# A change to a kernel

A Trainium2 kernel in raw Bass. Each change is traced through the code before it is run; then its result is given, and at the end why.

## The inputs

From the reference program:

~~~python
D_MODEL = 1024
BATCH = 1
SEQ = 1024
DEPTH = 1
D_CONV_A = D_MODEL
D_CONV_B = D_MODEL
K_SHORT = 3
K_CONF = 31
D_IN = 3 * D_CONV_A + 2 * D_CONV_B + 2 * D_MODEL
N_GROUPS = 4
EXPERTS_PER_GROUP = 8
N_EXPERTS = N_GROUPS * EXPERTS_PER_GROUP
TOP_K = 2
D_EXPERT = D_MODEL // 2
BLOCK_ROWS = 128
RMS_EPS = 1e-6
LN_EPS = 1e-5
kernel_name = "hybrid_shortconv_conformer_hmoe_block"
_drawn_inputs = setup_inputs
def setup_inputs(seed: int = 0) -> dict:
    key = jax.random.key(seed)
    ks = jax.random.split(key, 24)
    D, L = D_MODEL, DEPTH
    def nrm(k, shape, scale):
        return jax.random.normal(k, shape, jnp.float32) * scale
    return {
        "x": nrm(ks[0], (BATCH, SEQ, D), 1.0),
        "c": nrm(ks[1], (BATCH, D), 1.0),
        "w_ada": nrm(ks[2], (L, D, 6 * D), 0.5 * D ** -0.5),
        "b_ada": nrm(ks[3], (L, 6 * D), 0.02),
        "g_norm1": 1.0 + nrm(ks[4], (L, D), 0.05),
        "w_in": nrm(ks[5], (L, D, D_IN), D ** -0.5),
        "conv_a": nrm(ks[6], (L, K_SHORT, D_CONV_A), K_SHORT ** -0.5),
        "w_a_out": nrm(ks[7], (L, D_CONV_A, D), D_CONV_A ** -0.5),
        "conv_b": nrm(ks[8], (L, K_CONF, D_CONV_B), K_CONF ** -0.5),
        "b_conv_b": nrm(ks[9], (L, D_CONV_B), 0.02),
        "ln_conv_g": 1.0 + nrm(ks[10], (L, D_CONV_B), 0.05),
        "ln_conv_b": nrm(ks[11], (L, D_CONV_B), 0.02),
        "w_b_out": nrm(ks[12], (L, D_CONV_B, D), D_CONV_B ** -0.5),
        "w_o": nrm(ks[13], (L, D, D), D ** -0.5),
        "g_norm2": 1.0 + nrm(ks[14], (L, D), 0.05),
        "w_router_g": nrm(ks[15], (L, D, N_GROUPS), D ** -0.5),
        "b_router_g": nrm(ks[16], (L, N_GROUPS), 0.01),
        "w_router_e": nrm(ks[17], (L, D, N_EXPERTS), D ** -0.5),
        "b_router_e": nrm(ks[18], (L, N_EXPERTS), 0.01),
        "w_gate": nrm(ks[19], (L, N_EXPERTS, D, D_EXPERT), D ** -0.5),
        "w_up": nrm(ks[20], (L, N_EXPERTS, D, D_EXPERT), D ** -0.5),
        "w_down": nrm(ks[21], (L, N_EXPERTS, D_EXPERT, D), D_EXPERT ** -0.5),
        "g_final": 1.0 + nrm(ks[22], (D,), 0.05),
    }
def setup_inputs(seed=0):
    import zlib
    import numpy as np
    out = dict(_drawn_inputs(seed))
    spreads = {}
    factors = {'b_conv_b': 8.0,
     'ln_conv_g': 6.513,
     'ln_conv_b': 8.0,
     'g_norm2': 3.245,
     'b_router_g': 8.0,
     'b_router_e': 6.962}
    for name, (base, spread) in spreads.items():
        noise = np.random.default_rng([zlib.crc32(name.encode()), seed]).standard_normal(out[name].shape)
        drawn = base * np.exp(spread * noise) if base else spread * noise
        out[name] = __import__('jax').numpy.asarray(drawn.astype(out[name].dtype))
    for name, factor in factors.items():
        out[name] = (out[name] * factor).astype(out[name].dtype)
    return out
~~~

## The kernel

This version passes the check below. Parts that the changes do not touch are left out, as marked.

~~~python
from contextlib import ExitStack
import numpy as np
import concourse.bass as bass
from concourse import mybir
F32 = mybir.dt.float32
F32R = mybir.dt.float32r
I32 = mybir.dt.int32
ALU = mybir.AluOpType
ACT = mybir.ActivationFunctionType
AX_X = mybir.AxisListType.X
P = 128
RMS_EPS = 1e-6
# ... lines 13 to 31 left out
def slab_turn(n):
    j = n - 8 * NK
    slot = j % 3
    before = [8 * NK - 4, 8 * NK - 1, 8 * NK - 2][j] if j < 3 else n - 3
    return slot, 8 * W_PER_ROUND[slot] + j // 3, before
def encoder_block(nc, x, c, w_ada, b_ada, g_norm1, w_in, conv_a, w_a_out, conv_b, b_conv_b, ln_g, ln_b,
                  w_b_out, w_o, g_norm2, w_rg, b_rg, w_re, b_re, w_gate, w_up, w_down, g_final, out):
    S, D = x.shape
    KT = D // P
    NT = S // P
    H = S // 2
    KB, KA = conv_b.shape[0], conv_a.shape[0]
    PAD_B, PAD_A = KB // 2, KA // 2
    NG = w_rg.shape[1]
    NE = w_re.shape[1]
# ... lines 47 to 50 left out
    NBLK = PAIRS // P + NE
    NR = NG + NE
    assert D == S == 1024 and KT == 8 and NT == 8 and F == 512 and NBLK % 2 == 0
    with ExitStack() as ctx:
        base = (nc.sbuf_base + 63) // 64 * 64
        def at(name, offset, shape, dtype):
            return nc.alloc_sbuf_tensor_at(name, shape, dtype, offset=base + offset)
        T4 = 4 * D
        oA, oAl, oB, oBl = 0, 8 * T4, 16 * T4, 24 * T4
        oW = 32 * T4
# ... lines 61 to 84 left out
        w_raw = at("w_raw", oW, [P, 3, KT * P], F32)
        w_hi = at("w_hi", oW + 3 * T4, [P, 3, KT * P], F32R)
        w_lo = at("w_lo", oW + 6 * T4, [P, 3, KT * P], F32R)
        wo_buf = [at(f"wo_raw{i}", oW + o * T4, [P, D], F32) for i, o in enumerate((4, 7, 5, 8))]
        stream = at("stream", oS, [P, 4, D], F32)
        rows = at("rows", oR, [P, 4, D], F32)
        GT1, SH2, A2, GT2 = range(4)
        top = [oM]
        def small(name, shape, dtype=F32):
            n = int(np.prod(shape[1:])) * 4
            t = at(name, top[0], shape, dtype)
            top[0] += (n + 31) // 32 * 32
            return t
        glu_w = S + 2 * PAD_B
        glu = small("glu", [P, glu_w])
        s1 = at("s1", oM, [P, S], F32)
# ... lines 101 to 111 stand in the diff
        msq, root, newt = small("msq", [P, NT]), small("root", [P, NT]), small("newton", [P, NT])
        assert base + top[0] <= nc.sbuf_usable_end, (base + top[0], nc.sbuf_usable_end)
        junk3 = at("junk3", oW, [P, D], F32)
        h2 = at("h2", oW + T4, [P, 2, D], F32)
# ... lines 116 to 121 stand in the diff
        def rt(name, shape, dtype=F32):
            n = int(np.prod(shape[1:])) * 4
            t = at(name, ro[0], shape, dtype)
            ro[0] += (n + 31) // 32 * 32
            assert ro[0] <= oS + T4
# ... lines 127 to 160 left out
        idx_all = at("idx_all", oM + 1280, [P, NBLK + 2], I32)
# ... lines 162 to 174 left out
        xT_hi = at("xT_hi", oX, [P, 2, KT * P], F32R)
        xT_lo = at("xT_lo", oX + 2 * T4, [P, 2, KT * P], F32R)
        y_sb = at("y_sb", oX + 4 * T4, [P, 2, D], F32)
        xg = at("xg", oX + 6 * T4, [P, 2, D], F32)
        sg = at("sg", oX + 8 * T4, [P, F], F32)
        hid = at("hid", oX + 8 * T4 + 2048, [P, F], F32)
        y_last = at("y_last", 0, [P, D], F32)
        assert oX + 8 * T4 + 4096 <= oR
        f_x = [at("f_x0", 4 * 4 * C8, [P, 4, D], F32), at("f_x1", (NCH + 4) * 4 * C8, [P, 4, D], F32)]
        f_o = at("f_o", (2 * NCH + 4) * 4 * C8, [P, 4, D], F32)
        f_junk = at("f_junk", oX + 4 * T4, [P, D], F32)
        ps = ctx.enter_context(nc.psum_tensor("ps", [P, 4, S], F32))
        def dram(name, shape, dtype=F32):
            return nc.dram_tensor(name, shape, dtype, kind="Internal").ap()
        d_a = dram("d_short", [D, S])
        d_g = [dram("d_gate_a", [D, S]), dram("d_gate_b", [D, S])]
# ... lines 191 to 196 stand in the diff
        s_rows_in, s_g2_in, s_wr_in = sem("bias_rows_in"), sem("gfin_in"), sem("router_in")
        st_full = [sem(f"stream_full{i}") for i in range(4)]
# ... lines 199 to 209 left out
        s_conf, s_mean, s_cent, s_sq, s_var = sem("conf_ready"), sem("mean_ps"), sem("centred"), sem("squared"), sem("var_ps")
        s_ln, s_lsig, s_sw, s_bhi, s_blo = sem("ln_t"), sem("ln_sig"), sem("swish"), sem("conf_hi"), sem("conf_lo")
        ev2 = sem("evac_out")
        s_ma, sp_ma = sem("ma_ready"), sem("ma_spilled")
# ... lines 214 to 219 stand in the diff
                                                     sem("logits_ps"), sem("logits_sb"))
        s_exp, s_mask, s_rank, s_tab, s_pos = sem("exp_ready"), sem("mask_ready"), sem("rank_ps"), sem("tab_ready"), sem("pos_ready")
# ... lines 222 to 227 left out
        xg_full = [sem("xg_full0"), sem("xg_full1")]
        t_done, xThi, xTlo = sem("xT_done"), sem("xT_hi_done"), sem("xT_lo_done")
        sgd, hd, a_h = sem("sg_done"), sem("hid_done"), sem("hid_gated")
        ht_ps, ht_hi, ht_lo = sem("hT_ps"), sem("hT_hi_done"), sem("hT_lo_done")
        y_ev, y_st, h2_free, p_step, p_copy, moe_done = sem("y_evac"), sem("y_stored"), sem("h2_free"), sem("pool_step"), sem("pool_copy"), sem("moe_done")
# ... lines 233 to 250 left out
        M_WO = M_G2 + 1
        M_XR = M_WO + 1
        def tile(m):
            return stream[:, m % 4, :]
# ... lines 255 to 268 left out
        WO_SLAB = NK * KT + 2 * KT
# ... lines 270 to 273 left out
        def wait_wo(eng, k):
            if k < 3:
                slot, turn, _ = slab_turn(WO_SLAB + k)
                eng.wait_ge(wr_full[slot], 16 * (turn + 1))
# ... lines 278 to 282 left out
        def _(sp):
            def held(s, value):
                sp.wait_ge(s, value)
                sp.sem_inc(sp_step, 1)
# ... lines 287 to 294 left out
            sp.dma_start(rows[0:1, :, :], b_ada[2:6].unsqueeze(0)).then_inc(s_rows_in, 16)
            sp.wait_ge(s_cols, 2)
            with sp.Fori(0, KT) as ch:
                for kind in range(NK):
# ... lines 299 to 301 left out
                    if kind in (0, 2, 4, 5):
                        q = (0, 2, 4, 5).index(kind)
                        held(st_free[q], ch + M_ADA2 // 4)
                        sp.dma_start(stream[:, q, :], w_ada[bass.ds(ch * P, P), (2 + q) * D:(3 + q) * D]).then_inc(st_full[q], 16)
            def load_slab(n):
                slot, _, before = slab_turn(n)
                sp.wait_ge(w_lo_done, before + 1 + CREDIT_SLAB)
                sp.dma_start(raw3[:, slot], slab_out(n)).then_inc(wr_full[slot], 16)
# ... lines 310 to 314 left out
                load_tile(sp, M_A + k, d_a[k * P:(k + 1) * P, :])
            for j in range(KT):
# ... lines 317 to 322 stand in the diff
                sp.wait_ge(sp_ma, 16 * (j + 1))
                load_tile(sp, M_GB + 2 * j + 1, d_ma[j * P:(j + 1) * P, :])
                if j < KT - 3:
                    load_slab(n0 + KT + 3 + j)
                else:
                    k = j - (KT - 3)
                    slot, _, before = slab_turn(WO_SLAB + k)
                    sp.wait_ge(w_lo_done, before + 1 + CREDIT_SLAB)
                    sp.dma_start(wo_raw(k), w_o[k * P:(k + 1) * P, :]).then_inc(wr_full[slot], 16)
# ... lines 332 to 334 left out
            load_tile(sp, M_G2, g_norm2.partition_broadcast(P).rearrange("p a n -> p (a n)"))
            load_tile(sp, M_WO, w_o[(KT - 1) * P:KT * P, :])
            for i in range(NT):
                load_tile(sp, M_XR + i, x[i * P:(i + 1) * P, :])
                if i == 0:
                    sp.wait_ge(pe_slab, n0 + 2 * KT + CREDIT_SLAB)
                    sp.dma_start(w_r[:, :, 0:NG], w_rg.rearrange("(k p) n -> p k n", p=P)).then_inc(s_wr_in, 16)
                    sp.dma_start(w_r[:, :, NG:NR], w_re.rearrange("(k p) n -> p k n", p=P)).then_inc(s_wr_in, 16)
                    sp.dma_start(b_r[:, 0:NG], b_rg.partition_broadcast(P).rearrange("p a n -> p (a n)")).then_inc(s_wr_in, 16)
                    sp.dma_start(b_r[:, NG:NR], b_re.partition_broadcast(P).rearrange("p a n -> p (a n)")).then_inc(s_wr_in, 16)
            def load_gu(q, e):
                for part, w in ((0, w_gate), (1, w_up)):
                    dst = e_raw[:, q, part * D:(part + 1) * D].rearrange("p (k n) -> p k n", k=2)
                    src = w[bass.ds(e, 1), 2 * q * P:2 * (q + 1) * P, :].rearrange("a (p k) n -> p (a k) n", p=P)
                    sp.dma_start(dst, src).then_inc(e_full[q], 16)
# ... lines 350 to 365 left out
            with sp.Fori(0, NBLK) as b:
                with sp.If(b + 1 < n_blk):
# ... lines 368 to 372 left out
                    with sp.If(n_blk < b + 3):
                        for q in range(4):
                            sp.wait_ge(gu_lo, b * 4 + (4 + q + 1))
                            sp.sem_inc(e_full[q], 32)
# ... lines 377 to 381 left out
            for i in range(NT):
                sp.dma_start(f_x[i // 4][:, i % 4, :], d_x1[i * P:(i + 1) * P, :]).then_inc(x_full[i], 16)
                if i == 0:
                    sp.dma_start(rows[:, SH2, :], g_final.partition_broadcast(P).rearrange("p a n -> p (a n)")).then_inc(s_g2_in, 16)
# ... lines 386 to 391 left out
        def _(pool):
            g = nc.gpsimd
            steps = [0]
            def step(ins):
                steps[0] += 1
                ins.then_inc(s_fill, 1)
                pool.wait_ge(s_fill, steps[0])
            def held(s, value):
                pool.wait_ge(s, value)
                pool.sem_inc(p_step, 1)
# ... lines 402 to 406 left out
            g.memset(rows[:], 0.0).then_inc(s_const, 1)
            pool.wait_ge(s_const, 1)
            pool.wait_ge(s_a1, 1)
            for k in range(1, KT, 2):
                if k >= 3:
                    pool.wait_ge(s_hlo, k - 1)
                g.tensor_scalar(hsc[:, 1, :], xnT[:, k, :], a1[:, k:k + 1], modc[:, 0, k:k + 1], ALU.mult, ALU.add).then_inc(s_hp, 1)
# ... lines 414 to 417 left out
            def channel(ch):
                held(dve_evac, ch * 3 + (3 + CREDIT_DVE_EVAC))
                pool.dma_start(d_a[bass.ds(ch * P, P), :], conv_acc_a[:]).then_inc(sp_a, 16)
                for q in range(2):
                    held(act_evac, ch * 4 + (3 + q + CREDIT_ACT_EVAC))
                    pool.dma_start(d_g[q][bass.ds(ch * P, P), :], gate_st[:, q, :]).then_inc(sp_g[q], 16)
                for spilled, free in ((sp_a, a_free), (sp_g[0], g_free[0]), (sp_g[1], g_free[1])):
                    pool.wait_ge(spilled, ch * 16 + 16)
                    pool.sem_inc(free, 1)
            with pool.Fori(0, KT - 1) as ch:
# ... lines 428 to 430 left out
                g.tensor_tensor(running, running, conf[:, bass.ds(ch * S, S)], ALU.add).then_inc(s_csum, 1)
# ... lines 432 to 435 left out
            for j in range(KT):
# ... lines 437 to 439 left out
                pool.sem_inc(st_free[(M_GA + j) % 4], 1)
# ... lines 441 to 443 left out
            step(g.affine_select(out=tri[:], in_=ones[:], compare_op=ALU.is_gt, fill=0.0, base=0,
# ... lines 445 to 448 left out
            step(g.affine_select(out=tri_i[:], in_=ones[:], compare_op=ALU.is_ge, fill=0.0, base=0,
# ... lines 450 to 454 left out
            pool.sem_inc(s_const, 1)
            for i in range(NT):
                pool.wait_ge(s_x1, i + 1)
                pool.dma_start(d_x1[i * P:(i + 1) * P, :], tile(M_XR + i)).then_inc(sp_x1, 16)
# ... lines 459 to 464 stand in the diff
            step(g.memset(xg[:], 0.0))
            step(g.memset(idx_all[:, NBLK:], 2 * PAIRS))
            pool.wait_ge(s_pos, 1)
            def gather(slot, blk, n_copied):
                g.tensor_copy(g_idx[:, slot:slot + 1], idx_all[:, bass.ds(blk, 1)]).then_inc(p_copy, 1)
                held(p_copy, n_copied)
                g.indirect_dma_start(xg[:, slot, :], None, d_h2, bass.IndirectOffsetOnAxis(ap=g_idx[:, slot:slot + 1], axis=0),
                                     bounds_check=S - 1, oob_is_err=False).then_inc(xg_full[slot], 16)
            def scatter(rows_ap, idx_ap):
# ... lines 474 to 481 stand in the diff
            gather(1, 3, 4)
            g.tensor_copy(s_idx[:, 0:1], idx_all[:, 0:1]).then_inc(p_copy, 1)
            pool.wait_ge(p_copy, 5)
            pool.wait_ge(y_ev, 1 + CREDIT_Y)
            scatter(y_sb[:, 0, :], s_idx[:, 0:1])
            with pool.Fori(0, NBLK // 2 - 1) as pair:
                for s in range(2):
                    b = pair * 2 + (2 + s)
                    with pool.If(b < n_blk):
                        held(t_done, b + 1)
                        gather(s, b + 2, b * 2 + 2)
                        g.tensor_copy(s_idx[:, 1 - s:2 - s], idx_all[:, bass.ds(b - 1, 1)]).then_inc(p_copy, 1)
                        held(p_copy, b * 2 + 3)
                        pool.wait_ge(y_st, b * 16 - 16)
                        pool.sem_inc(y_free, 1)
                        held(y_ev, b + CREDIT_Y)
                        scatter(y_sb[:, 1 - s, :], s_idx[:, 1 - s:2 - s])
            g.tensor_copy(s_last[:], idx_all[:, bass.ds(n_blk - 1, 1)]).then_inc(p_copy, 1)
# ... lines 500 to 505 left out
            pool.sem_inc(moe_done, 1)
        @block.scalar
        def _(act):
# ... lines 509 to 514 left out
            for i in range(NT):
# ... lines 516 to 519 left out
                a.activation(xn[:, i, :], xn[:, i, :], ACT.Copy, scale=rstd[:, i:i + 1]).then_inc(s_xn, 1)
            act.sem_inc(act_evac, CREDIT_ACT_EVAC)
            for q in range(2):
                act.sem_inc(g_free[q], CREDIT_FREE)
            def split(n, slot, full, before):
                act.wait_ge(wr_full[slot], full)
                act.wait_ge(pe_slab, before)
                a.copy(w_hi[:, slot, :], w_raw[:, slot, :]).then_inc(w_hi_done, 1)
# ... lines 528 to 533 left out
            def channel(ch, last):
                for kind in range(NK):
# ... lines 536 to 542 left out
                    if name == "short_c":
                        act.wait_ge(dve_evac, ch * 3 + (2 - 3 + CREDIT_DVE_EVAC))
                        act.wait_ge(pe_slab, n_done)
                        a.copy(c_sb[:], src).then_inc(act_evac, 1)
                    if last and kind == NK - 1:
                        for k in range(KT):
# ... lines 549 to 553 left out
                            a.copy(A_hi[:, k, :], tile(M_A + k)).then_inc(s_ahi, 1)
# ... lines 555 to 567 left out
            def split2(n):
                if n < n0 + 2 * KT:
                    slot, turn, before = slab_turn(n)
# ... lines 571 to 580 left out
            def conf_hi(k):
                act.wait_ge(s_sw, k + 1)
                a.copy(B_hi[:, k, :], (s2 if k % 2 else ln_sw0)[:]).then_inc(s_bhi, 1)
            for j in range(KT):
                split2(n0 + j + 2)
                if j == 1:
                    for q in (GT1, SH2, A2, GT2):
                        act.wait_ge(s_bc, q + 1)
                        a.copy(rows[:, q, :], ps[:, 2 + q % 2, :]).then_inc(s_bcev, 1)
# ... lines 590 to 602 left out
            def wo_hi(k):
# ... lines 604 to 608 left out
                a.copy(B_hi[:, k, :], wo_raw(k)).then_inc(s_ohi, 1)
            for j in range(KT):
                if j == KT - 1:
                    for k in range(KT - 1):
                        wo_hi(k)
                act.wait_ge(s_m, j + 1)
# ... lines 615 to 632 stand in the diff
            a.activation(gsm[:, 5, :], gsm[:, 4, :], ACT.Exp).then_inc(s_exp, 1)
            a.activation(act_warm[:], ident[:, 0:1], ACT.Sigmoid).then_inc(s_warm, 1)
            def gu_split(q, full, before):
# ... lines 636 to 638 left out
                a.copy(e_hi[:, q, :], e_raw[:, q, :]).then_inc(gu_hi, 1)
            def d_split(q, full, before):
                act.wait_ge(e_full[4 + q], full)
# ... lines 642 to 650 stand in the diff
            def gate(par, value, before):
                act.wait_ge(gu_used, value)
# ... lines 653 to 655 left out
            for q in range(4):
                gu_split(q, 32, None)
# ... lines 658 to 664 stand in the diff
            gu_split(3, 64, 4)
            for q in range(2):
                d_split(q, 16, None)
            with act.Fori(0, NBLK // 2) as pair:
                for s in range(2):
                    b, par = pair * 2 + (1 + s), 1 - s
                    with act.If(b < n_blk):
                        x_hi(1 - par, b + 2)
# ... lines 673 to 686 left out
        def _(dve):
            v = nc.vector
            steps = [0]
            def step(ins):
                steps[0] += 1
                ins.then_inc(dv, 1)
                dve.wait_ge(dv, steps[0])
            def held(s, value):
                dve.wait_ge(s, value)
                dve.sem_inc(dve_held, 1)
# ... lines 697 to 701 left out
            dve.sem_inc(dve_evac, CREDIT_DVE_EVAC)
            dve.sem_inc(w_lo_done, CREDIT_SLAB)
            dve.sem_inc(a_free, CREDIT_FREE)
            dve.sem_inc(s_cols, 1)
            def split(slot, n_hi):
                dve.wait_ge(w_hi_done, n_hi)
                v.tensor_tensor(w_lo[:, slot, :], w_raw[:, slot, :], w_hi[:, slot, :].bitcast(F32), ALU.subtract).then_inc(w_lo_done, 1)
            def rms(stage, i):
                n = stage * NT + i + 1
                m, r, t = msq[:, i:i + 1], rstd[:, i:i + 1], newt[:, i:i + 1]
                v.tensor_scalar(m, ss[:, i:i + 1], 1.0 / D, RMS_EPS, ALU.mult, ALU.add).then_inc(s_msq, 1)
# ... lines 713 to 721 left out
            for i in range(NT):
# ... lines 723 to 726 left out
                for q in range(2):
# ... lines 728 to 735 left out
                    dve.sem_inc(st_free[m % 4], 1)
            dve.sem_inc(s_macc, 1)
# ... lines 738 to 744 left out
            dve.sem_inc(s_a1, 1)
# ... lines 746 to 750 left out
            def h_even(k):
                if k >= 2:
                    dve.wait_ge(s_hlo, k - 1)
                v.tensor_scalar(hsc[:, 0, :], xnT[:, k, :], a1[:, k:k + 1], modc[:, 0, k:k + 1], ALU.mult, ALU.add).then_inc(s_h, 1)
            h_even(0)
            for k in range(KT):
# ... lines 757 to 761 left out
                v.tensor_tensor(A_lo[:, k, :], hsc[:, k % 2, :], A_hi[:, k, :].bitcast(F32), ALU.subtract).then_inc(s_hlo, 1)
# ... lines 763 to 768 left out
            def channel(ch, last):
# ... lines 770 to 774 left out
                for kind in range(NK):
# ... lines 776 to 803 left out
                    if kind in (0, 2, 4, 6):
# ... lines 805 to 808 left out
                        dve.sem_inc(st_free[q], 1)
                    if last and kind == NK - 1:
                        for k in range(KT):
                            dve.wait_ge(s_ahi, k + 1)
                            v.tensor_tensor(A_lo[:, k, :], tile(M_A + k), A_hi[:, k, :].bitcast(F32), ALU.subtract).then_inc(s_alo, 1)
                            dve.wait_ge(s_alo, k + 1)
                            dve.sem_inc(st_free[(M_A + k) % 4], 1)
                        split(W_SLOT[k2], ch * NK + (kind + 3))
                    for t in (LAST_TAPS if last else TAPS).get(kind, []):
# ... lines 818 to 822 left out
                        else:
                            if last:
                                dve.wait_ge(s_csum, KT + 1)
                            v.scalar_tensor_tensor(conf[:, bass.ds(ch * S, S)], glu[:, t:t + S], w, conv_acc_b[:],
                                                   ALU.mult, ALU.add).then_inc(s_conf, 1)
# ... lines 828 to 849 left out
            def conf_lo(k):
                dve.wait_ge(s_bhi, k + 1)
                v.tensor_tensor(B_lo[:, k, :], (s2 if k % 2 else ln_sw0)[:], B_hi[:, k, :].bitcast(F32), ALU.subtract).then_inc(s_blo, 1)
            def add_squares(k, other, ready, n):
# ... lines 854 to 856 left out
                v.tensor_tensor(conf_sq[:, k, :], conf_sq[:, k, :], conf_sq[:, other, :], ALU.add).then_inc(s_sqs, 1)
            for j in range(KT):
# ... lines 859 to 862 left out
                if j == 1:
                    dve.wait_ge(s_mean, 1)
                    for k in range(KT):
                        u = conf[:, k * S:(k + 1) * S]
                        v.scalar_tensor_tensor(u, ps[:, 2, :], -1.0, u, ALU.mult, ALU.add).then_inc(s_cent, 1)
# ... lines 868 to 875 left out
                if j == 3:
                    dve.wait_ge(s_cent, KT)
                    dve.wait_ge(s_var, 1)
                    v.tensor_scalar(ps[:, 3, :], ps[:, 3, :], LN_EPS, None, ALU.add).then_inc(s_lnv, 1)
# ... lines 880 to 883 left out
                    step(v.scalar_tensor_tensor(s2[:], s2[:], -0.5, ps[:, 3, :], ALU.mult, ALU.mult))
                    step(v.scalar_tensor_tensor(ps[:, 3, :], s2[:], 1.5, s1[:], ALU.add, ALU.mult))
# ... lines 886 to 891 left out
            def wo_lo(k):
                dve.wait_ge(s_ohi, k + 1)
                v.tensor_tensor(B_lo[:, k, :], wo_raw(k), B_hi[:, k, :].bitcast(F32), ALU.subtract).then_inc(s_olo, 1)
                dve.wait_ge(s_olo, k + 1)
            for j in range(KT):
                if j == KT - 1:
                    for k in range(KT - 1):
# ... lines 899 to 904 stand in the diff
                dve.wait_ge(pe_slab, n0 + KT + j + 1 + CREDIT_SLAB)
                wait_tile(dve, mg)
# ... lines 907 to 912 stand in the diff
                else:
                    dve.wait_ge(s_blo, KT)
                v.tensor_tensor(s2[:], s1[:], tile(mm), ALU.add).then_inc(s_m, 1)
                dve.wait_ge(s_m, j + 1)
                dve.sem_inc(st_free[mm % 4], 1)
                dve.wait_ge(s_mhi, j + 1)
                v.tensor_tensor(A_lo[:, j, :], s2[:], A_hi[:, j, :].bitcast(F32), ALU.subtract).then_inc(s_mlo, 1)
                split2(n0 + KT + j + 2)
            wo_lo(KT - 1)
# ... lines 922 to 929 stand in the diff
                step(v.tensor_tensor(s1[:], ps[:, i % 2, :], rows[:, GT1, :], ALU.mult))
# ... lines 931 to 947 stand in the diff
            def bc(ap, shape):
                return ap.to_broadcast(shape)
# ... lines 950 to 952 left out
            def one_hot(dst, values, best, iota, width, tmp):
                shape = [P, NT, width]
                step(v.tensor_tensor(tmp, values, bc(best.unsqueeze(2), shape), ALU.is_equal))
                step(v.scalar_tensor_tensor(tmp, tmp, -FAR, iota, ALU.mult, ALU.add))
                step(v.tensor_reduce(row(2), tmp, AX_X, ALU.min))
                step(v.tensor_tensor(dst, tmp, bc(row(2).unsqueeze(2), shape), ALU.is_equal))
            lg, lexp = logits[:, :, 0:NG], logits[:, :, NG:NR]
            step(v.tensor_reduce(row(0), lg, AX_X, ALU.max))
            step(v.tensor_tensor(tg[:], lg, bc(row(0).unsqueeze(2), [P, NT, NG]), ALU.subtract))
            dve.sem_inc(s_e, 1)
# ... lines 963 to 975 left out
            dve.sem_inc(s_e, 1)
# ... lines 977 to 982 left out
            dve.sem_inc(s_mask, 1)
# ... lines 984 to 993 left out
            dve.sem_inc(s_nb, 1)
# ... lines 995 to 1006 left out
            for k in range(2):
# ... lines 1008 to 1013 left out
                if k == 0:
# ... lines 1015 to 1018 left out
                    dve.sem_inc(s_cmp, 1)
            dve.wait_ge(s_tabp, 1)
            step(v.tensor_copy(tab[:, NBLK:NBLK + 1], ps[0:1, 1, H + NBLK:H + NBLK + 1]))
            step(v.tensor_scalar(tab[:, NBLK + 1:NBLK + 2], ps[0:1, 1, H + NBLK:H + NBLK + 1], -1.0, None, ALU.add))
            v.tensor_scalar(tab[:, 0:NBLK], ps[0:1, 1, H:H + NBLK], float(NE - 1), None, ALU.min).then_inc(s_tab, 1)
            dve.wait_ge(s_inv, 1)
            step(v.tensor_scalar(no_row[:], ps[:, 2, 0:NBLK], 0.0, 2.0 * PAIRS, ALU.is_equal, ALU.mult))
            step(v.scalar_tensor_tensor(idx_all[:, 0:NBLK], ps[:, 2, 0:NBLK], -1.0, no_row[:], ALU.add, ALU.add))
            v.tensor_copy(w_all[:], ps[:, 2, NBLK:2 * NBLK]).then_inc(s_pos, 1)
            for s, n in ((hd, CREDIT_HID), (y_ev, CREDIT_Y), (y_free, CREDIT_STORE)):
                dve.sem_inc(s, n)
            def gu_split(q, value):
                dve.wait_ge(gu_hi, value)
                v.tensor_tensor(e_lo[:, q, :], e_raw[:, q, :], e_hi[:, q, :].bitcast(F32), ALU.subtract).then_inc(gu_lo, 1)
# ... lines 1033 to 1041 stand in the diff
                dve.wait_ge(a_h, n)
                v.tensor_tensor(hid[:], ps[:, par, F:2 * F], hid[:], ALU.mult).then_inc(hd, 1)
            def h_lo(value):
                dve.wait_ge(ht_hi, value)
                v.tensor_tensor(hT_lo[:].rearrange("p f n -> p (f n)"), ps[:, 3, 0:F],
                                hT_hi[:].rearrange("p f n -> p (f n)").bitcast(F32), ALU.subtract).then_inc(ht_lo, 1)
            def y_out(dst, blk, used):
                dve.wait_ge(d_used, used)
                v.scalar_tensor_tensor(dst, ps[:, 3, :], w_all[:, bass.ds(blk, 1)], rows[:, GT2, :], ALU.mult, ALU.mult).then_inc(y_ev, 1)
            n_blk = dve.value_load(tab[0:1, NBLK:NBLK + 1], min_val=PAIRS // P, max_val=NBLK - 1)
            for q in range(2):
                gu_split(q, q + 1)
# ... lines 1054 to 1060 stand in the diff
            gu_split(3, 8)
            for q in range(2):
                d_split(q, q + 1)
            with dve.Fori(0, NBLK // 2) as pair:
                for s in range(2):
                    b, par = pair * 2 + (1 + s), 1 - s
                    with dve.If(b < n_blk):
                        x_lo(1 - par, b + 2)
# ... lines 1069 to 1089 left out
        def _(pe):
# ... lines 1091 to 1095 left out
            pe.sem_inc(pe_slab, CREDIT_SLAB)
# ... lines 1097 to 1152 left out
            def mean():
                pe.wait_ge(act_evac, CREDIT_ACT_EVAC + 4 * KT)
                for q in (GT1, SH2, A2, GT2):
                    if q >= 2:
                        pe.wait_ge(s_bcev, q - 1)
                    rows_sum(q, 2 + q % 2)
                pe.wait_ge(s_bcev, 3)
# ... lines 1160 to 1162 left out
            def variance():
                pe.wait_ge(s_sqs, 6)
                pe.wait_ge(s_bcev, 4)
                statistic(ps[:, 3, :], [conf_sq[:, 0, :], conf_sq[:, 4, :]], s_var)
            pe.wait_ge(dve_evac, CREDIT_DVE_EVAC + 3 * KT)
            for j in range(KT):
                slot, _, _ = slab_turn(n0 + j)
# ... lines 1170 to 1174 left out
                slab_product(slot, ps[:, j % 2, :], s_alo if j == 0 else None, None, (5, variance) if j == 3 else None).then_inc(pe_slab, 1)
                if j == 1:
                    mean()
            for j in range(KT):
                slot, _, _ = slab_turn(n0 + KT + j)
# ... lines 1180 to 1182 left out
                else:
                    pe.wait_ge(ev2, j - 1)
                for k in range(KT):
                    if j == 0:
                        pe.wait_ge(s_blo, k + 1)
                    for h in range(2):
                        ch_ = slice(h * H, (h + 1) * H)
                        last = three(ps[:, j % 2, ch_], w_hi[:, slot, k * P:(k + 1) * P], w_lo[:, slot, k * P:(k + 1) * P],
                                     B_hi[:, k, ch_], B_lo[:, k, ch_], k == 0, k == KT - 1)
# ... lines 1192 to 1211 stand in the diff
                for k in range(KT):
                    if i == 0:
                        pe.wait_ge(s_olo, k + 1)
                        pe.wait_ge(s_mlo, k + 1)
                    for h in range(2):
                        ch_ = slice(h * H, (h + 1) * H)
                        last = three(ps[:, i % 2, ch_], A_hi[:, k, i * P:(i + 1) * P], A_lo[:, k, i * P:(i + 1) * P],
                                     B_hi[:, k, ch_], B_lo[:, k, ch_], k == 0, k == KT - 1)
                last.then_inc(pe_o, 1)
# ... lines 1221 to 1229 stand in the diff
            t.matmul(ps[:, 0, 0:NT * NE], tri[:], mask[:].rearrange("p i e -> p (i e)"), start=True, stop=False)
            t.matmul(ps[:, 0, 0:NT * NE], ones[:], cum[:, 0:NT, :].rearrange("p i e -> p (i e)"), start=False, stop=True)
            t.matmul(ps[0:NE, 1, 0:1], cum[:, NT, :], ones[:, 0:1], start=True, stop=True).then_inc(s_rank, 1)
            pe.wait_ge(s_nb, 1)
            t.matmul(ps[:, 3, 0:NE], nb_b[:], tri[0:NE, 0:NE], start=True, stop=True).then_inc(s_start, 1)
            t.matmul(ps[0:NE, 3, H:H + 1], tri_i[0:NE, 0:NE], nb_e[:], start=True, stop=True).then_inc(s_pend, 1)
# ... lines 1236 to 1241 left out
            inverse(0)
            pe.wait_ge(s_cmp, 1)
# ... lines 1244 to 1254 stand in the diff
                    last = t.transpose(ps[:, 3, f * P:(f + 1) * P], hid[:, f * P:(f + 1) * P], ident[:])
                last.then_inc(ht_ps, 1)
            def gate_up(q, par, b):
                pe.wait_ge(gu_lo, b * 4 + (q + 1))
                for kk in range(2):
                    k = 2 * q + kk
                    for part in range(2):
                        mv = slice(part * D + kk * F, part * D + (kk + 1) * F)
                        last = three(ps[:, par, part * F:(part + 1) * F], xT_hi[:, par, k * P:(k + 1) * P], xT_lo[:, par, k * P:(k + 1) * P],
                                     e_hi[:, q, mv], e_lo[:, q, mv], k == 0, k == KT - 1)
                last.then_inc(gu_used, 1)
            def down(q, value):
                pe.wait_ge(d_lo, value)
                for kk in range(2):
                    f = 2 * q + kk
                    for h in range(2):
                        ch_ = slice(kk * D + h * H, kk * D + (h + 1) * H)
                        last = three(ps[:, 3, h * H:(h + 1) * H], hT_hi[:, f, :], hT_lo[:, f, :],
                                     e_hi[:, 4 + q, ch_], e_lo[:, 4 + q, ch_], f == 0, f == FT - 1)
                last.then_inc(d_used, 1)
            n_blk = pe.value_load(tab[0:1, NBLK:NBLK + 1], min_val=PAIRS // P, max_val=NBLK - 1)
# ... lines 1276 to 1283 stand in the diff
                for s in range(2):
                    b, par = pair * 2 + (1 + s), 1 - s
                    with pe.If(b < n_blk):
                        pe.wait_ge(xg_full[1 - par], pair * 16 + 32)
                        pe.wait_ge(xTlo, b + 1)
                        rows_transpose(1 - par)
# ... lines 1290 to 1308 left out
def kernel(**inputs):
# ... lines 1310 to 1323 left out
    S, D = arrays["in_x_dram"].shape
# ... lines 1325 to 1328 left out
~~~

## The check

Each version is built for the chip and then run in the instruction-level simulator with its race detector on. The run must end, and the outputs must be finite and agree with the reference within bounds. A version can fail by a data race, a semaphore race, a deadlock, NaN or inf, wrong values, a read of memory that it has not written, or a refusal by the build. The simulator fills memory that was never written with NaN and refuses most reads of bytes that still belong to an earlier tile.

## Change 1, to the kernel above

~~~diff
--- before.py
+++ after.py
@@ -101,11 +101,14 @@
         s2 = small("s2", [P, S])
         ident = small("ident", [P, P])
         ones = small("ones", [P, P])
+        mrow = at("mrow", top[0], [3 * KT, P], F32)
         mean_w = small("mean_w", [P, P])
         cols = small("cols", [P, KT, N_ROWS])
         colc = small("colc", [P, N_ROWS])
+        mod2c = at("mod2c", top[0], [P, 3, KT], F32)
         modc = small("modc", [P, 2, KT])
         a1 = small("a1", [P, KT])
+        a2c = at("a2c", top[0], [P, KT], F32)
         sig_c = small("sig_c", [P, KT])
         ss = small("ss", [P, NT])
         rstd = small("rstd", [P, NT])
@@ -116,6 +119,10 @@
         w_r = at("w_r", oW + 3 * T4, [P, KT, NR], F32)
         b_r = at("b_r", oW + 3 * T4 + 2048, [P, NR], F32)
         logits = at("logits", oW + 3 * T4 + 4096, [P, NT, NR], F32)
+        w_r2 = at("w_r2", oW + 3 * T4 + 2240, [P, KT, NR], F32)
+        w_sh = at("w_sh", oW + 3 * T4 + 5248, [P, KT, NR], F32)
+        cst = at("cst", oW + 3 * T4 + 6400, [P, NR], F32)
+        x1T_last = at("x1T_last", oB, [P, S], F32)
         tri = at("tri", oW + 3 * T4 + 8192, [P, P], F32)
         onesr = ones
         ro = [oW + 3 * T4 + 8192 + 512]
@@ -191,6 +198,7 @@
         d_ma = dram("d_ma", [D, S])
         d_x1 = dram("d_x1", [S, D])
         d_h2 = dram("d_h2", [S, D])
+        d_mod2 = dram("d_mod2", [2, D])
         def sem(name):
             return ctx.enter_context(nc.semaphore(name))
         s_par, s_const, s_fill = sem("params_in"), sem("const_ready"), sem("const_steps")
@@ -214,6 +222,8 @@
         s_m, s_mhi, s_mlo = sem("m_f32"), sem("m_hi"), sem("m_lo")
         s_bc, s_bcev = sem("rows_ps"), sem("rows_act")
         s_ohi, s_olo = sem("wo_hi"), sem("wo_lo")
+        s_mod2, s_modT, s_modTev, s_wr2, s_cst, s_cstev = (sem("mod2_rows"), sem("mod2T_ps"), sem("mod2T_sb"), sem("w_r2_ready"),
+                                                           sem("cst_ps"), sem("cst_sb"))
         s_bk, wo_full = sem("last_out_slab_k"), [sem(f"wo_full{i}") for i in range(4)]
         pe_o, s_x1, s_ss3, s_h2 = sem("pe_o"), sem("x1_ready"), sem("ssq3"), sem("h2_ready")
         sp_x1, sp_h2, s_h2T, s_h2Tc, s_lg, s_lgev = (sem("x1_spilled"), sem("h2_spilled"), sem("h2T_ps"), sem("h2T_sb"),
@@ -317,6 +327,14 @@
                 sp.wait_ge(sp_g[0], 16 * (j + 1))
                 load_tile(sp, M_GA + j, d_g[0][j * P:(j + 1) * P, :])
                 load_slab(n0 + 3 + j)
+                if j == KT - 2:
+                    sp.wait_ge(s_bcev, 3)
+                    sp.wait_ge(s_var, 1)
+                    sp.dma_start(d_mod2.unsqueeze(0), rows[0:1, SH2:A2 + 1, :]).then_inc(s_mod2, 16)
+                    sp.dma_start(mrow[2 * KT:3 * KT, :], g_norm2.rearrange("a (k p) -> (a k) p", p=P)).then_inc(s_mod2, 16)
+                if j == KT - 1:
+                    sp.wait_ge(s_mod2, 32)
+                    sp.dma_start(mrow[0:2 * KT, :], d_mod2.rearrange("q (k p) -> (q k) p", p=P)).then_inc(s_mod2, 16)
             for j in range(KT):
                 sp.wait_ge(sp_g[1], 16 * (j + 1))
                 load_tile(sp, M_GB + 2 * j, d_g[1][j * P:(j + 1) * P, :])
@@ -459,6 +477,8 @@
                 pool.wait_ge(s_h2, i + 1)
                 pool.dma_start(d_h2[i * P:(i + 1) * P, :], h2[:, i % 2, :]).then_inc(sp_h2, 16)
                 pool.wait_ge(sp_x1, 16 * (i + 1))
+                if i < NT - 4:
+                    pool.wait_ge(s_h2T, i + 1)
                 pool.sem_inc(st_free[(M_XR + i) % 4], 1)
                 pool.wait_ge(sp_h2, 16 * (i + 1))
                 pool.sem_inc(h2_free, 1)
@@ -474,8 +494,10 @@
                 g.indirect_dma_start(d_x1, bass.IndirectOffsetOnAxis(ap=idx_ap, axis=0), rows_ap, None,
                                      bounds_check=S - 1, oob_is_err=False, compute_op=ALU.add).then_inc(y_st, 16)
             n_blk = pool.value_load(tab[0:1, NBLK:NBLK + 1], min_val=PAIRS // P, max_val=NBLK - 1)
-            gather(0, 0, 1)
-            gather(1, 1, 2)
+            for slot in range(2):
+                g.indirect_dma_start(xg[:, slot, :], None, d_h2, bass.IndirectOffsetOnAxis(ap=idx_all[:, slot:slot + 1], axis=0),
+                                     bounds_check=S - 1, oob_is_err=False).then_inc(xg_full[slot], 16)
+                pool.sem_inc(p_copy, 1)
             pool.wait_ge(t_done, 1)
             gather(0, 2, 3)
             pool.wait_ge(t_done, 2)
@@ -615,18 +637,21 @@
                 a.copy(A_hi[:, j, :], s2[:]).then_inc(s_mhi, 1)
                 split2(n0 + KT + j + 2)
             wo_hi(KT - 1)
-            def h2_copy(i):
+            def x1T_copy(i):
                 act.wait_ge(s_h2T, i + 1)
-                if i >= 1:
-                    act.wait_ge(s_lg, i)
-                a.copy(s2[:], ps[:, 2, :]).then_inc(s_h2Tc, 1)
+                if i == NT - 1:
+                    a.copy(x1T_last[:], ps[:, 0, :]).then_inc(s_h2Tc, 1)
+                else:
+                    if i >= 1:
+                        act.wait_ge(s_lg, i)
+                    a.copy(s2[:], ps[:, 2, :]).then_inc(s_h2Tc, 1)
             for i in range(NT):
                 act.wait_ge(s_x1, i + 1)
                 a.activation(junk3[:], tile(M_XR + i), ACT.Square, accum_out=ss[:, i:i + 1]).then_inc(s_ss3, 1)
                 take_root(1, i)
                 if i >= 1:
-                    h2_copy(i - 1)
-            h2_copy(NT - 1)
+                    x1T_copy(i - 1)
+            x1T_copy(NT - 1)
             act.wait_ge(s_e, 1)
             a.activation(tg[:], tg[:], ACT.Exp).then_inc(s_exp, 1)
             act.wait_ge(s_e, 2)
@@ -642,9 +667,9 @@
                 if before is not None:
                     act.wait_ge(d_used, before)
                 a.copy(e_hi[:, 4 + q, :], e_raw[:, 4 + q, :]).then_inc(d_hi, 1)
-            def x_hi(slot, value):
+            def x_hi(slot, value, bank=2):
                 act.wait_ge(t_done, value)
-                a.copy(xT_hi[:, slot, :], ps[:, 2, :]).then_inc(xThi, 1)
+                a.copy(xT_hi[:, slot, :], ps[:, bank, :]).then_inc(xThi, 1)
             def h_hi(value):
                 act.wait_ge(ht_ps, value)
                 a.copy(hT_hi[:].rearrange("p f n -> p (f n)"), ps[:, 3, 0:F]).then_inc(ht_hi, 1)
@@ -658,7 +683,7 @@
             act.wait_ge(s_tab, 1)
             n_blk = act.value_load(tab[0:1, NBLK:NBLK + 1], min_val=PAIRS // P, max_val=NBLK - 1)
             x_hi(0, 1)
-            x_hi(1, 2)
+            x_hi(1, 2, 1)
             for q in range(3):
                 gu_split(q, 64, q + 1)
             gate(0, 4, None)
@@ -899,6 +924,7 @@
                         wo_lo(k)
                     wait_tile(dve, M_G2)
                     dve.wait_ge(s_bcev, 4)
+                    dve.wait_ge(s_mod2, 32)
                     step(v.scalar_tensor_tensor(rows[:, A2, :], rows[:, A2, :], 1.0, tile(M_G2), ALU.add, ALU.mult))
                     dve.sem_inc(st_free[M_G2 % 4], 1)
                 mg, mm = M_GB + 2 * j, M_GB + 2 * j + 1
@@ -907,6 +933,10 @@
                 step(v.tensor_tensor(s1[:], ps[:, j % 2, :], tile(mg), ALU.mult))
                 dve.sem_inc(ev2, 1)
                 dve.sem_inc(st_free[mg % 4], 1)
+                if j == 2:
+                    dve.wait_ge(s_modT, 1)
+                    step(v.tensor_copy(mod2c[:].rearrange("p q k -> p (q k)"), ps[:, 2, 0:3 * KT]))
+                    dve.sem_inc(s_modTev, 1)
                 wait_tile(dve, mm)
                 if j >= 1:
                     dve.wait_ge(s_mlo, j)
@@ -922,8 +952,13 @@
             dve.sem_inc(st_free[M_WO % 4], 1)
             def logits_evac(i):
                 dve.wait_ge(s_lg, i + 1)
+                raw = ps[:, 3, 0:NR] if i < NT - 1 else ps[:, 3, H:H + NR]
+                v.scalar_tensor_tensor(logits[:, i, :], raw, rstd[:, i:i + 1], cst[:], ALU.mult, ALU.add).then_inc(s_lgev, 1)
+            def router_weights():
                 dve.wait_ge(s_wr_in, 64)
-                v.tensor_tensor(logits[:, i, :], ps[:, 3, 0:NR], b_r[:], ALU.add).then_inc(s_lgev, 1)
+                step(v.scalar_tensor_tensor(a2c[:], mod2c[:, 1, :], 1.0, mod2c[:, 2, :], ALU.add, ALU.mult))
+                v.tensor_tensor(w_r2[:], w_r[:], a2c[:].unsqueeze(2).to_broadcast([P, KT, NR]), ALU.mult).then_inc(s_wr2, 1)
+                v.tensor_tensor(w_sh[:], w_r[:], mod2c[:, 0, :].unsqueeze(2).to_broadcast([P, KT, NR]), ALU.mult).then_inc(s_wr2, 1)
             for i in range(NT):
                 xt = tile(M_XR + i)
                 dve.wait_ge(pe_o, i + 1)
@@ -931,17 +966,23 @@
                 dve.sem_inc(ev2, 1)
                 wait_tile(dve, M_XR + i)
                 v.tensor_tensor(xt, s1[:], xt, ALU.add).then_inc(s_x1, 1)
+                if i == 2:
+                    dve.wait_ge(s_cst, 1)
+                    step(v.tensor_tensor(cst[:], ps[:, 3, H:H + NR], b_r[:], ALU.add))
+                    dve.sem_inc(s_cstev, 1)
                 if i >= 2:
                     logits_evac(i - 2)
                 dve.wait_ge(s_ss3, i + 1)
                 step(rms(1, i))
+                if i == NT - 1:
+                    logits_evac(NT - 2)
                 if i >= 2:
                     dve.wait_ge(h2_free, i - 1)
-                    dve.wait_ge(s_h2T, i - 1)
                 hh = h2[:, i % 2, :]
                 step(v.scalar_tensor_tensor(hh, xt, rstd[:, i:i + 1], rows[:, A2, :], ALU.mult, ALU.mult))
                 v.tensor_tensor(hh, hh, rows[:, SH2, :], ALU.add).then_inc(s_h2, 1)
-            logits_evac(NT - 2)
+                if i == 0:
+                    router_weights()
             logits_evac(NT - 1)
             dve.wait_ge(s_lgev, NT)
             dve.wait_ge(s_const, 2)
@@ -1033,9 +1074,9 @@
             def d_split(q, value):
                 dve.wait_ge(d_hi, value)
                 v.tensor_tensor(e_lo[:, 4 + q, :], e_raw[:, 4 + q, :], e_hi[:, 4 + q, :].bitcast(F32), ALU.subtract).then_inc(d_lo, 1)
-            def x_lo(slot, value):
+            def x_lo(slot, value, bank=2):
                 dve.wait_ge(xThi, value)
-                v.tensor_tensor(xT_lo[:, slot, :], ps[:, 2, :], xT_hi[:, slot, :].bitcast(F32), ALU.subtract).then_inc(xTlo, 1)
+                v.tensor_tensor(xT_lo[:, slot, :], ps[:, bank, :], xT_hi[:, slot, :].bitcast(F32), ALU.subtract).then_inc(xTlo, 1)
             def hidden(par, n):
                 dve.wait_ge(sgd, n)
                 v.tensor_tensor(hid[:], ps[:, par, 0:F], sg[:], ALU.mult).then_inc(a_h, 1)
@@ -1054,7 +1095,7 @@
             x_lo(0, 1)
             for q in range(2, 4):
                 gu_split(q, q + 1)
-            x_lo(1, 2)
+            x_lo(1, 2, 1)
             for q in range(3):
                 gu_split(q, 4 + q + 1)
             hidden(0, 1)
@@ -1192,20 +1233,36 @@
                     if j == KT - 1 and k < KT - 1:
                         last.then_inc(s_bk, 1)
                 last.then_inc(pe_slab, 1)
-            def h2_transpose(i):
-                pe.wait_ge(s_h2, i + 1)
-                if i >= 1:
+                if j == 1:
+                    pe.wait_ge(s_mod2, 48)
+                    t.transpose(ps[:, 2, 0:3 * KT], mrow[:], ident[0:3 * KT, 0:3 * KT]).then_inc(s_modT, 1)
+            def x1_transpose(i):
+                pe.wait_ge(s_x1, i + 1)
+                if i == NT - 1:
+                    pe.wait_ge(ev2, KT + NT - 1)
+                elif i >= 1:
                     pe.wait_ge(s_h2Tc, i)
+                else:
+                    pe.wait_ge(s_modTev, 1)
+                dst = ps[:, 0 if i == NT - 1 else 2, :]
                 for k in range(KT):
-                    last = t.transpose(ps[:, 2, k * P:(k + 1) * P], h2[:, i % 2, k * P:(k + 1) * P], ident[:])
+                    last = t.transpose(dst[:, k * P:(k + 1) * P], tile(M_XR + i)[:, k * P:(k + 1) * P], ident[:])
                 last.then_inc(s_h2T, 1)
             def router(i):
+                if i == 0:
+                    pe.wait_ge(s_wr2, 2)
+                    for k in range(KT):
+                        last = t.matmul(ps[:, 3, H:H + NR], ones[:], w_sh[:, k, :], start=(k == 0), stop=(k == KT - 1))
+                    last.then_inc(s_cst, 1)
                 pe.wait_ge(s_h2Tc, i + 1)
-                pe.wait_ge(s_wr_in, 64)
-                if i >= 1:
+                x1T = s2 if i < NT - 1 else x1T_last
+                dst = ps[:, 3, 0:NR] if i < NT - 1 else ps[:, 3, H:H + NR]
+                if i == NT - 1:
+                    pe.wait_ge(s_cstev, 1)
+                elif i >= 1:
                     pe.wait_ge(s_lgev, i)
                 for k in range(KT):
-                    last = t.matmul(ps[:, 3, 0:NR], s2[:, k * P:(k + 1) * P], w_r[:, k, :], start=(k == 0), stop=(k == KT - 1))
+                    last = t.matmul(dst, x1T[:, k * P:(k + 1) * P], w_r2[:, k, :], start=(k == 0), stop=(k == KT - 1))
                 last.then_inc(s_lg, 1)
             for i in range(NT):
                 pe.wait_ge(ev2, KT - 1 + i)
@@ -1221,9 +1278,9 @@
                 if i >= 2:
                     router(i - 2)
                 if i >= 1:
-                    h2_transpose(i - 1)
+                    x1_transpose(i - 1)
+            x1_transpose(NT - 1)
             router(NT - 2)
-            h2_transpose(NT - 1)
             router(NT - 1)
             pe.wait_ge(s_mask, 1)
             pe.wait_ge(ev2, KT + NT)
@@ -1244,11 +1301,11 @@
             t.matmul(ps[0:1, 1, H:H + NBLK + 1], ones[0:NE, 0:1], cmp_b[:], start=True, stop=True).then_inc(s_tabp, 1)
             inverse(1).then_inc(s_inv, 1)
             pe.wait_ge(s_pos, 1)
-            def rows_transpose(slot):
+            def rows_transpose(slot, bank=2):
                 for k in range(KT):
                     pair_k = xg[:, slot, k // 2 * 2 * P:(k // 2 + 1) * 2 * P].rearrange("t (p w) -> t w p", w=2)
                     cols_k = pair_k[:, k % 2, :]
-                    last = t.transpose(ps[:, 2, k * P:(k + 1) * P], cols_k, ident[:])
+                    last = t.transpose(ps[:, bank, k * P:(k + 1) * P], cols_k, ident[:])
                 last.then_inc(t_done, 1)
             def hidden_transpose():
                 for f in range(FT):
@@ -1276,8 +1333,7 @@
             pe.wait_ge(xg_full[0], 16)
             rows_transpose(0)
             pe.wait_ge(xg_full[1], 16)
-            pe.wait_ge(xTlo, 1)
-            rows_transpose(1)
+            rows_transpose(1, 1)
             for q in range(4):
                 gate_up(q, 0, 0)
             with pe.Fori(0, NBLK // 2) as pair:
~~~

### Trace

1. Hunks in order.
- Overlays: `mrow` on `mean_w`, `mod2c` on `modc`/`a1`, `a2c` on `sig_c`.
- New `w_r2`, `w_sh`, `cst` beside `w_r`/`logits`; `x1T_last` at `oB`.
- DRAM `d_mod2`; six semaphores.
- SP: three DMAs counted on `s_mod2`, at j=6 and j=7.
- Pool: waits for `s_h2T` before freeing tiles 0..3; the first two gathers take `idx_all` directly.
- ACT: `x1T_copy` replaces `h2_copy`; `x_hi` gains a bank.
- DVE: `s_mod2` wait, `mod2c` copy at j=2, `router_weights`, `cst`, `logits_evac` scaled by `rstd`, one evacuation moved; `x_lo` gains a bank.
- PE: `mrow` transpose, `x1_transpose`, constant product, last router into `ps[:,3,H:]`; `rows_transpose(1, 1)` with the `xTlo` wait dropped.

2. Does `mrow` overwrite `mean_w` too early? `mean_w` is 512 bytes per partition and so is `mrow`, on 24 partitions. SP waits `s_var` 1, which PE posts from the variance product in the first loop at j=3, after `mean()` at j=1. By j=6 SP has already issued slab n0+9, so the variance needs nothing SP still owes. `pe.wait_ge(s_mod2, 48)` needs all three DMAs, and the third is issued only after the full 32. No cycle.

3. Is `rows` A2 captured before DVE rewrites it? `s_bcev` 3 means GT1, SH2 and A2 are copied; DVE has `wait_ge(s_mod2, 32)` before `(A2+1)*g`. Closed.

4. Layout: `mrow` row q*8+k, column p holds feature k*128+p; the transpose gives `ps[p, 2, q*8+k]`, matching `w_r` as "p k n". q=0 is shift, 1 scale, 2 g. The result is rstd·(x1·(1+scale)g·w) + shift·w + b, algebraically the old logits. The transpose operands are [24,128], a 24-square identity and a [128,24] output, all starting at partition 0: legal.

5. Bytes above oW+3*T4: `w_r` 0..1152, `b_r` 2048..2192, `w_r2` 2240..3392, `logits` 4096..5248, `w_sh` 5248..6400, `cst` 6400..6544, `tri` 8192. Disjoint. The first write to `w_r2` follows `s_wr_in` 64, whose DMAs follow `pe_slab` n0+2KT. `wo_buf[0]` at oW+4*T4 lies under `w_sh`, but DVE has finished every `wo_lo` by then, each after `s_ohi`.
`mod2c` takes 96 bytes, exactly `modc` (64) plus `a1` (32). The printed readers of those are the early `hsc` products, which precede A_lo. Further readers may be in left-out lines.

6. Could PSUM pair 2 still be in use at the `mrow` transpose? PE has passed `s_blo` for every k at j=0, after the centring that read the mean, and A2's row was copied before `s_bcev` 3. DVE reads it at j=2 after `s_modT` 1; `x1_transpose(0)` waits `s_modTev` 1.

7. Router pipeline. First: PE iteration 1 does `x1_transpose(0)` after `s_x1` 1. PE iteration 2 posts `pe_o` 3, then `router(0)` waits `s_wr2` 2, which DVE posted after h2(0). DVE at i=2 waits `s_cst` 1, which comes before `s_lg` 1. `cst` sits in bank 7 (H=512) and row logits in bank 6, so the DVE read and the next PE write differ in bank.
Middle, i=4: PE `router(2)` needs `s_h2Tc` 3 (ACT iteration 3) and `s_lgev` 2 (DVE iteration 3), both reachable. Tile 4 needs pool iteration 0, which needs `s_h2T` 1, given in PE iteration 1.
Last: `x1_transpose(7)` waits `ev2` 15, meaning i=6 left `ps[:,0]`. Then `router(6)` needs `s_h2Tc` 7, which ACT gives after root 7; DVE issues `rms(1,7)` before `logits_evac(6)`. No cycle.

8. Pool skips the `s_h2T` wait for i=4..7 and later does `memset(xg)`, which may lie on stream tiles. Can that catch PE's read? Pool has waited `s_h2` 8. DVE's h2(7) comes after `logits_evac(NT - 2)`, which waits `s_lg` 7. PE issues `x1_transpose(7)` before `router(6)`, and the Trainium skill's TensorE page says matmuls complete in program order. Ordered, and the moved evacuation is what does it.

9. `x1T_last` at `oB` overwrites B_hi data. ACT writes it after `s_h2T` 8, behind all output matmuls. Its reader `router(7)` finishes before `s_e` 1 lets ACT continue to the expert splits. Fine.

10. Direct gathers: `s_pos` covers `idx_all`, and the pad columns were stepped. `sem_inc(p_copy,1)` twice keeps the count at 2, and `held(p_copy, 3)` still needs the next copy.

11. The bank for block 1: `rows_transpose(1, 1)` writes `ps[:,1,:]`. DVE's `tab` reads there precede `s_pos` 1. ACT and DVE read it through `x_hi(1, 2, 1)` and `x_lo(1, 2, 1)`, and PE waits `xTlo` b+1 = 2 at b=1. The buffer choice itself is sound.

12. The deleted line was `pe.wait_ge(xTlo, 1)`. What else did it guard? After it and `rows_transpose` comes `gate_up(q, 0, 0)`, reading `xT_hi[:, 0, ...]` and `xT_lo[:, 0, ...]`. Its only wait is `pe.wait_ge(gu_lo, b * 4 + (q + 1))`, so 1 for q=0 and 2 for q=1.
DVE's order is `gu_split(0)`, `gu_split(1)`, then `x_lo(0, 1)`, then `gu_split(2..3)`. So `gu_lo` 1 and 2 can be posted before `x_lo(0, 1)` is even issued.
ACT's `x_hi(0, 1)` writes `xT_hi[:, 0]` after `t_done` 1; nothing PE waits on before q=0 follows it. `xg_full[1]` comes from Pool's second gather, issued without any wait on `xThi` or `xTlo`. For q=2, `gu_lo` 3 follows `x_lo(0, 1)` in DVE order, so only q=0 and q=1 are exposed.

13. Concretely: PE finishes transposes 0, posts `t_done` 1, does eight more transposes, then with `gu_lo` already at 1 or more loads `xT_hi[:, 0, 0:P]` as weights. ACT may still be copying 1024 columns and DVE's subtraction has to follow that. PE's read and the ACT/DVE writes have no semaphore path between them. The Trainium skill's overview says engines run independently unless a semaphore joins them. The body of `three` is left out; its printed uses pass only operands and start/stop flags.

14. Weighing: the router rework closes everywhere the printed lines reach. The removed `xTlo` 1 wait leaves block 0's `gate_up(0)` and `gate_up(1)` unordered with the writes of `xT_hi`/`xT_lo` slot 0, on every schedule. Wrong values could follow, but the race detector should meet the unordered pair first. The forecast is a data race in SBUF.

Verdict before the run: it fails with a data race (chance of passing: 4 in 100).

### Result

The version failed with a data race.

~~~text
RaceCondition: Single-core race (core 0)
WRITE(xT_hi_152) without proper synchronization with prior op READ(xT_hi_152) which is PE instruction #4124, but this WRITE is only synchronized with PE instructions through #4111.
Prior Instruction I-5596 :  PE Matmult out=[dt.float32@ps_set+512:[[4096, 128], [1, 512]]] in=[dt.float32r@e_lo_151_set+1024:[[12288, 128], [1, 512]], dt.float32r@xT_hi_152_set:[[2048, 128], [1, 128]]] start_tensor_calc=False stop_tensor_calc=False tile_size=(128, 128) tile_position=(0, 0) 
Current Instruction I-1554 : ACT TensorCopy wait:S[xT_done]>=1 out=[dt.float32r@xT_hi_152_set:[[2048, 128], [1, 1024]]] in=[dt.float32@ps_set+2048:[[4096, 128], [1, 1024]]]  update:S[xT_hi_done]++1
~~~

## Trying a fix

Steps 12 and 13 found it: ACT's I-1554, synchronized with PE only through #4111, is `x_hi(0, 1)`; PE's I-5596, #4124, is a block 0 `gate_up` matmul reading `xT_hi`. `xTlo` 1 must precede `gate_up`; placed after `rows_transpose(1, 1)`, it keeps the bank 1 overlap.

~~~diff
--- before.py
+++ after.py
@@ -1335,4 +1335,5 @@
             pe.wait_ge(xg_full[1], 16)
             rows_transpose(1, 1)
+            pe.wait_ge(xTlo, 1)
             for q in range(4):
                 gate_up(q, 0, 0)
~~~

`xTlo` 1 follows `xThi` 1 in DVE's `x_lo(0, 1)`, so both halves of slot 0 are written before `gate_up` reads them. That chain needs only `t_done` 1 and the first splits, none waiting on block 0's products, so no cycle appears. The later increment for slot 1 follows the counted one on DVE, and block 1 still waits `xTlo` 2. The remaining risk is a fault in the router rework or bank 1 that the first race hid. Chance of passing: 88 in 100.

The patched version passed the check.

The patched version passed, which confirms that the missing order was the reported fault; it was not run on a chip. The patch cures it: block 0's gate and up products now follow both halves of its rows. It gives up no part of the change, since the second set of transposes still precedes the wait. The pass does not prove the bank 1 hunk or the router hunks one by one, as no run tested them alone.

## Why change 1 failed

Engines are ordered only by semaphores, a rule from the Trainium skill's overview. Before the change, `pe.wait_ge(xTlo, 1)` stood before `rows_transpose(1)`. It guarded the shared `ps[:, 2, :]` and also ordered `gate_up(q, 0, 0)` behind both halves of block 0's transposed rows.

A chip would be exposed too, since PE may load weights before ACT or DVE has written them; not run.

The trace in hindsight. The forecast was right, and by the reported cause. Step 12 decided it by asking what else the deleted `xTlo` wait guarded, and step 13 named the two sides of the race.

The recount holds: `w_r2` 2240..3392, `cst` 6400..6544, `mod2c` 96 bytes, `ev2` 15. The patched version keeps the router rework and passes, so the check reports nothing against what steps 2 to 11 accepted. It does not settle those points for a chip. Step 5 left further readers of `modc` and `a1` open, and which `wo_lo` reads `wo_buf[0]` rests on a left-out body. Step 13 relied on the unseen body of `three`; the message confirms that it reads `xT_hi` with no wait covering it.

To carry over. When a wait is removed because its shared PSUM bank was split, list every later access that the wait ordered, on that engine and on engines that wait for it. The list covers the bytes that the waited-for instruction and its engine's earlier compute instructions wrote or read, and also those of the instructions that its engine had itself waited for: the reported race is on `xT_hi`, which ACT writes, while `xTlo` counts DVE's subtraction. Check that some remaining order covers each access that conflicts.
